# A change to a kernel

A Trainium2 kernel in raw Bass. Each change is traced through the code before it is run; then its result is given, and at the end why.

## The inputs

From the reference program:

~~~python
D_MODEL = 1024
BATCH = 1
SEQ = 512
DEPTH = 2
N_A_LAYERS = DEPTH // 2
N_B_LAYERS = DEPTH - N_A_LAYERS
HEAD_DIM = 64
ROPE_DIMS = HEAD_DIM // 4
ROPE_THETA = 500000.0
NORM_EPS = 1e-5
Q_BLOCK = 128
DIFF_HEADS = 6
DIFF_V_DIM = 2 * HEAD_DIM
DIFF_QK_WIDTH = DIFF_HEADS * 2 * HEAD_DIM
DIFF_V_WIDTH = DIFF_HEADS * DIFF_V_DIM
MEM_TOKENS = 256
MEM_HEADS = 4
MEM_Q_WIDTH = MEM_HEADS * HEAD_DIM
DIL_GROUPS = ((128, 1), (512, 4), (2048, 16))
DIL_HEADS = 12
DIL_BLOCK = 128
DIL_QK_WIDTH = len(DIL_GROUPS) * DIL_HEADS * HEAD_DIM
A_IN_WIDTH = 2 * DIFF_QK_WIDTH + DIFF_V_WIDTH + MEM_Q_WIDTH
B_IN_WIDTH = DIL_QK_WIDTH + MEM_Q_WIDTH
MIX_OUT_WIDTH = DIFF_V_WIDTH + MEM_Q_WIDTH
PEER_HEADS = 8
PEER_N_KEYS = 128
PEER_N_EXPERTS = PEER_N_KEYS ** 2
PEER_TOPK = 16
PEER_QUERY_DIM = 256
PEER_HALF = PEER_QUERY_DIM // 2
PEER_CHUNK = 128
kernel_name = "hybrid_diffattn_dilated_peer_yoco"
_drawn_inputs = setup_inputs
def setup_inputs(seed: int = 0) -> dict:
    key = jax.random.key(seed)
    ks = jax.random.split(key, 18)
    f32 = jnp.float32
    def nrm(k, shape, scale):
        return jax.random.normal(k, shape, f32) * scale
    def gain(k, shape):
        return 1.0 + 0.02 * jax.random.normal(k, shape, f32)
    D = D_MODEL
    return {
        "x": nrm(ks[0], (BATCH, SEQ, D), 1.0),
        "mem": nrm(ks[1], (BATCH, MEM_TOKENS, D), 1.0),
        "norm_mix": gain(ks[2], (DEPTH, D)),
        "a_w_in": nrm(ks[3], (N_A_LAYERS, D, A_IN_WIDTH), D ** -0.5),
        "a_lambda": nrm(ks[4], (N_A_LAYERS, 4, HEAD_DIM), 0.1),
        "a_subln": gain(ks[5], (N_A_LAYERS, DIFF_V_DIM)),
        "b_w_in": nrm(ks[6], (N_B_LAYERS, D, B_IN_WIDTH), D ** -0.5),
        "norm_mem": gain(ks[7], (DEPTH, D)),
        "w_mem_kv": nrm(ks[8], (DEPTH, D, 2 * MEM_Q_WIDTH), D ** -0.5),
        "w_out": nrm(ks[9], (DEPTH, MIX_OUT_WIDTH, D), MIX_OUT_WIDTH ** -0.5),
        "norm_ffn": gain(ks[10], (DEPTH, D)),
        "peer_wq": nrm(ks[11], (DEPTH, D, PEER_HEADS * PEER_QUERY_DIM), D ** -0.5),
        "peer_keys": nrm(ks[12], (DEPTH, PEER_HEADS, 2, PEER_N_KEYS, PEER_HALF), PEER_HALF ** -0.5),
        "peer_u": nrm(ks[13], (DEPTH, PEER_N_EXPERTS, D), D ** -0.5),
        "peer_v": nrm(ks[14], (DEPTH, PEER_N_EXPERTS, D), PEER_TOPK ** -0.5),
        "shared_norm": gain(ks[15], (D,)),
        "shared_w_kv": nrm(ks[16], (D, 2 * DIL_QK_WIDTH), D ** -0.5),
        "final_norm": gain(ks[17], (D,)),
    }
def setup_inputs(seed=0):
    import zlib
    import numpy as np
    out = dict(_drawn_inputs(seed))
    spreads = {}
    factors = {'a_lambda': 3.219,
     'norm_mem': 7.605,
     'shared_norm': 7.251,
     'final_norm': 8.28,
     'a_subln': 2.968,
     'norm_ffn': 2.975}
    for name, (base, spread) in spreads.items():
        noise = np.random.default_rng([zlib.crc32(name.encode()), seed]).standard_normal(out[name].shape)
        drawn = base * np.exp(spread * noise) if base else spread * noise
        out[name] = jnp.asarray(drawn.astype(out[name].dtype))
    for name, factor in factors.items():
        out[name] = (out[name] * factor).astype(out[name].dtype)
    return out
~~~

## The kernel

This version passes the check below. Parts that the changes do not touch are left out, as marked.

~~~python
import math
from contextlib import ExitStack
import numpy as np
import concourse.bass as bass
from concourse import mybir
F32 = mybir.dt.float32
F32R = mybir.dt.float32r
BF16 = mybir.dt.bfloat16
U32 = mybir.dt.uint32
ALU = mybir.AluOpType
ACT = mybir.ActivationFunctionType
AX = mybir.AxisListType
ds = bass.ds
P = 128
D = 1024
S = 512
M = 256
HD = 64
KC = D // P
TT = S // P
MT = M // P
EPS = 1e-5
ROPE_DIMS = HD // 4
THETA = 500000.0
DIFF_HEADS = 6
MEM_HEADS = 4
DIL_HEADS = 12
DIL = 4
# ... lines 29 to 32 left out
NEG = -1e30
PARTNER = [(i + ROPE_DIMS // 2) % ROPE_DIMS if i < ROPE_DIMS else i for i in range(32)]
HEADS = 8
TOPK = 16
NK = 128
LOWEST = -3.4e38
# ... lines 39 to 41 left out
TB = 32
NTB = S // TB
G_MIX0, G_MIX1, G_MEM0, G_MEM1, G_FFN0, G_FFN1, G_SHARED = range(7)
class Steps:
    def __init__(self, eng, sem):
        self.eng, self.sem, self.n, self.turn = eng, sem, 0, 0
    def mark(self, ins):
        ins.then_inc(self.sem, 1)
        self.n += 1
    def wait(self):
        self.eng.wait_ge(self.sem, self.turn + self.n)
# ... lines 53 to 55 left out
class Side:
    def __init__(self, st, pairs):
        self.pairs = pairs
        self.loaded = [st.sem(f"side{n}") for n in range(len(pairs))]
    def start(self, sp):
        for (dst, src), sem in zip(self.pairs, self.loaded):
            sp.dma_start(dst, src).then_inc(sem, 16)
    def wait(self, sp):
        for sem in self.loaded:
            sp.wait_ge(sem, 16)
class Stage:
    def __init__(self, nc, name):
        self.nc, self.name, self.ctx, self.sems = nc, name, ExitStack(), []
    def sb(self, name, shape, dt=F32, side=None):
        return self.ctx.enter_context(self.nc.sbuf_tensor(f"{self.name}_{name}", shape, dt, side=side))
    def ps(self, name, shape, dt=F32):
        return self.ctx.enter_context(self.nc.psum_tensor(f"{self.name}_{name}", shape, dt))
    def sem(self, name):
        self.sems.append(self.nc.alloc_semaphore(f"{self.name}_{name}"))
        return self.sems[-1]
    def __enter__(self):
        return self
    def __exit__(self, kind, *_):
        if kind is None and self.sems:
            self.nc.clear_and_free_semaphores(self.sems)
            self.nc.all_engine_barrier(sem_only=True)
        self.ctx.close()
def load_stage(nc, name, pairs):
    with Stage(nc, name) as st:
        loaded = [st.sem(f"loaded{n}") for n in range(len(pairs))]
        with nc.Block() as block:
            @block.sync
            def _(sp):
                for n, (dst, src) in enumerate(pairs):
                    sp.dma_start(dst, src).then_inc(loaded[n], 16)
                for sem in loaded:
                    sp.wait_ge(sem, 16)
def rstd_stage(nc, name, src, width, out, side=()):
    n_src = len(src)
    with Stage(nc, name) as st:
        junk = st.sb("junk", [P, width])
        ssq = st.sb("ssq", [P, n_src])
        squared, meaned, rooted, done = [st.sem(s) for s in ("squared", "meaned", "rooted", "done")]
        side = Side(st, side)
        with nc.Block() as block:
            @block.sync
            def _(sp):
                side.start(sp)
                side.wait(sp)
            @block.vector
            def _(dve):
                for n in range(n_src):
                    if n:
                        dve.wait_ge(squared, n)
                    dve.tensor_tensor_reduce(junk[:, :], src[n], src[n], 1.0, 0.0, ALU.mult, ALU.add,
                                             ssq[:, n:n + 1]).then_inc(squared, 1)
                dve.wait_ge(squared, n_src)
                dve.tensor_scalar(ssq[:, :], ssq[:, :], 1.0 / width, EPS, ALU.mult, ALU.add).then_inc(meaned, 1)
                dve.wait_ge(rooted, 1)
                dve.reciprocal(out, ssq[:, :]).then_inc(done, 1)
                dve.wait_ge(done, 1)
            @block.scalar
            def _(act):
                act.wait_ge(meaned, 1)
                act.activation(ssq[:, :], ssq[:, :], ACT.Sqrt).then_inc(rooted, 1)
def turn_stage(nc, name, ident, parts, out, gain, rstd=None, norm=True, side=()):
    out_hi, out_lo = out
    n_part = len(parts)
    with Stage(nc, name) as st:
        diag = st.sb("diag", [P, n_part, P]) if rstd is not None else None
        junk = st.sb("junk", [P, 2, D]) if rstd is not None and norm else None
        ssq = st.sb("ssq", [P, n_part]) if rstd is not None and norm else None
        bank = st.ps("bank", [P, 4, 512])
        squared, meaned, rooted, inverted, diag_ready, turned, hi_ready, moved = [
            st.sem(s) for s in ("squared", "meaned", "rooted", "inverted", "diag_ready", "turned", "hi_ready",
# ... lines 131 to 133 left out
        side = Side(st, side)
# ... lines 135 to 138 left out
        with nc.Block() as block:
            @block.sync
            def _(sp):
                side.start(sp)
                side.wait(sp)
            @block.tensor
            def _(pe):
                for f in range(KC):
                    if f >= 4:
                        pe.wait_ge(moved, f - 3)
                    for n, (view, _) in enumerate(parts):
# ... lines 150 to 152 left out
                        else:
                            if f == 0:
                                pe.wait_ge(diag_ready, n + 1)
                            last = pe.matmul(to, rows, diag[:, n, :], start=True, stop=True)
                    last.then_inc(turned, 1)
# ... lines 158 to 196 left out
def feature_proj_stage(nc, name, w_dram, first, n_tiles, h, cols, out, rope=None, plain=None, side=()):
# ... lines 198 to 207 left out
        bank = st.ps("bank", [P, 2, 512])
        w_loaded = [st.sem(f"w_loaded{u}") for u in range(2)]
        hi_ready, lo_ready, summed, bank_free = [
            st.sem(s) for s in ("hi_ready", "lo_ready", "summed", "bank_free")]
# ... lines 212 to 216 left out
        side = Side(st, side)
# ... lines 218 to 233 left out
            def _(act):
                with act.Fori(0, turns) as i:
                    for u in range(2):
                        act.wait_ge(w_loaded[u], i * 16 + 16)
                        act.wait_ge(summed, i * 2 + (u + 1))
                        for s in range(2):
                            act.activation(half(w_hi, u, s), half(w, u, s), ACT.Copy).then_inc(hi_ready, 1)
            @block.gpsimd
            def _(pool):
                with pool.Fori(0, turns) as i:
                    for u in range(2):
                        for s in range(2):
                            pool.wait_ge(hi_ready, i * 4 + (2 * u + s + 1))
                            pool.tensor_tensor(half(w_lo, u, s), half(w, u, s), half(w_hi, u, s).bitcast(F32),
                                               ALU.subtract).then_inc(lo_ready, 1)
# ... lines 249 to 302 left out
def token_proj_stage(nc, name, w_dram, first, n_chunks, cw, lhs, out, add=False, side=()):
    tiles = len(lhs)
# ... lines 305 to 310 left out
        bank = st.ps("bank", [P, 4, 512])
        w_loaded = [[st.sem(f"w_loaded{u}_{s}") for s in range(NS)] for u in range(2)]
        hi_ready, lo_ready, summed, moved = [st.sem(s) for s in ("hi_ready", "lo_ready", "summed", "moved")]
        side = Side(st, side)
# ... lines 315 to 318 left out
            def _(sp):
                for c in range(n_chunks):
                    if c >= 2:
                        sp.wait_ge(lo_ready, (c - 1) * NS)
                    for s in range(NS):
                        at = slice(s * KS, (s + 1) * KS)
                        sp.dma_start(w[:, c % 2, at, :], w_dram[first + c, :, at, :]).then_inc(w_loaded[c % 2][s], 16)
                side.start(sp)
                side.wait(sp)
            @block.scalar
            def _(act):
                for c in range(n_chunks):
                    if c >= 2:
                        act.wait_ge(summed, (c - 1) * tiles)
                    for s in range(NS):
                        act.wait_ge(w_loaded[c % 2][s], 16 * (c // 2 + 1))
                        act.activation(piece(w_hi, c, s), piece(w, c, s), ACT.Copy).then_inc(hi_ready, 1)
            @block.gpsimd
            def _(pool):
                for c in range(n_chunks):
                    for s in range(NS):
                        pool.wait_ge(hi_ready, c * NS + s + 1)
                        pool.tensor_tensor(piece(w_lo, c, s), piece(w, c, s), piece(w_hi, c, s).bitcast(F32),
                                           ALU.subtract).then_inc(lo_ready, 1)
# ... lines 343 to 357 left out
            def _(dve):
                for c in range(n_chunks):
                    for t in range(tiles):
                        n = c * tiles + t
                        dve.wait_ge(summed, n + 1)
                        to = out(t, c)
                        if add:
                            dve.tensor_tensor(to, bank[:, n % 4, 0:cw], to, ALU.add).then_inc(moved, 1)
                        else:
                            dve.tensor_copy(to, bank[:, n % 4, 0:cw]).then_inc(moved, 1)
def attention_stage(nc, name, ident, units, width, vw, neg_lam=None, side=()):
# ... lines 369 to 376 left out
        t_ps = st.ps("t_ps", [P, 2, 512])
        o_ps = st.ps("o_ps", [P, 2, 512])
        scored, maxed, biased, exped, mixed, turned, t_moved, valued, o_moved, own = [
            st.sem(s) for s in ("scored", "maxed", "biased", "exped", "mixed", "turned", "t_moved",
                                "valued", "o_moved", "own")]
# ... lines 382 to 390 left out
        side = Side(st, side)
        with nc.Block() as block:
            @block.sync
            def _(sp):
                side.start(sp)
                side.wait(sp)
# ... lines 397 to 418 left out
                def turn(n, b):
                    fr = comb[:, n % 2, b * P:(b + 1) * P] if diff else \
                        e[:, n % 2, b // 4, (b % 4) * P:(b % 4 + 1) * P]
                    mm = pe.transpose(t_ps[:, b // 4, (b % 4) * P:(b % 4 + 1) * P], fr, ident[:, :])
                    if b == len(units[n][1]) - 1:
                        mm.then_inc(turned, 1)
# ... lines 425 to 538 left out
    tiles = TT
# ... lines 540 to 546 left out
        bank = st.ps("bank", [P, 4, 512])
        w_loaded = [[st.sem(f"w_loaded{u}_{s}") for s in range(NS)] for u in range(2)]
        hi_ready, lo_ready, summed, moved, spread = [
            st.sem(s) for s in ("hi_ready", "lo_ready", "summed", "moved", "spread")]
        with nc.Block() as block:
            @block.sync
            def _(sp):
                for c in range(n_chunks):
                    if c >= 2:
                        sp.wait_ge(lo_ready, (c - 1) * KC)
                    for s in range(NS):
                        at = slice(s * KS, (s + 1) * KS)
                        sp.dma_start(w[:, c % 2, at, :], w_dram[c, :, at, :]).then_inc(w_loaded[c % 2][s], 16)
# ... lines 560 to 593 left out
                def lower(c, k):
                    dve.wait_ge(hi_ready, c * KC + k + 1)
                    dve.scalar_tensor_tensor(out=w_lo[:, c % 2, k, :], in0=w[:, c % 2, k, :], scalar=gain(k),
                                             in1=w_hi[:, c % 2, k, :].bitcast(F32), op0=ALU.mult,
                                             op1=ALU.subtract).then_inc(lo_ready, 1)
# ... lines 599 to 608 left out
def dilated_stage(nc, name, ident, ident_b, masks, h, w_dram, gain, rope, v, mem, o, mix_dram):
# ... lines 610 to 621 left out
    cos, sin = rope
    mem_kT, mem_v = mem
# ... lines 624 to 632 left out
    with Stage(nc, name) as st:
# ... lines 634 to 636 left out
        q_memT = st.sb("q_memT", [P, MT, S])
# ... lines 638 to 645 left out
        both = st.sb("both", [P, 2, 2, DIL, 2, W])
# ... lines 647 to 651 left out
        part = st.sb("part", [P, 2, DIL, 2, HD])
        bank = st.ps("bank", [P, 2, 512])
        s_ps = st.ps("s_ps", [P, 2, 2, HALF])
        t_ps = st.ps("t_ps", [P, 2, 512])
# ... lines 656 to 659 left out
            st.sem(s) for s in ("hi_ready", "lo_ready", "summed", "bank_free", "shuffled", "sin_ready", "rot_done",
                                "scored", "maxed", "biased", "exped", "turned", "t_moved", "valued", "inverted",
                                "o_moved", "near_stored", "near_loaded", "shifted", "cexped", "combined", "own")]
# ... lines 663 to 667 left out
        with nc.Block() as block:
            @block.sync
            def _(sp):
                def load(m):
                    sp.dma_start(w[:, m % 2, :, :], w_dram[m]).then_inc(w_loaded[m % 2], 16)
# ... lines 673 to 754 left out
                def turn(n):
                    pe.wait_ge(exped, n + 1)
                    if n:
                        pe.wait_ge(t_moved, n)
                    for hh in range(2):
                        for b in range(4):
                            mm = pe.transpose(t_ps[:, hh, b * P:(b + 1) * P],
                                              e[:, n % 2, hh, b // 2, (b % 2) * P:(b % 2 + 1) * P], ident[:, :])
                    mm.then_inc(turned, 1)
# ... lines 764 to 817 left out
            def _(dve):
                step = Steps(dve, own)
                def lower(K):
                    m, k = K // KC, K % KC
                    dve.wait_ge(hi_ready, K + 1)
                    dve.scalar_tensor_tensor(out=w_lo[:, m % 2, k, :], in0=w[:, m % 2, k, :], scalar=gain(m, k),
                                             in1=w_hi[:, m % 2, k, :].bitcast(F32), op0=ALU.mult,
                                             op1=ALU.subtract).then_inc(lo_ready, 1)
# ... lines 826 to 857 left out
                def finish(n):
# ... lines 859 to 861 left out
                    dve.reciprocal(rec[:, :, :], stat_at(n, 1)).then_inc(inverted, 1)
                    dve.wait_ge(inverted, n + 1)
# ... lines 864 to 871 left out
                def shift(i):
# ... lines 873 to 877 left out
                    dve.tensor_tensor(below[:, 1, :, :], far[:, :, :, HD], peak[:, :, :],
                                      ALU.subtract).then_inc(shifted, 1)
                def combine(i):
# ... lines 881 to 886 left out
                    wide = [P, DIL, 2, HD]
# ... lines 888 to 892 left out
                    dve.tensor_tensor(o[:, :, 2 * i * HD:2 * (i + 1) * HD].rearrange("p r (h c) -> p r h c", c=HD),
                                      part[:, 0, :, :, :], part[:, 1, :, :, :], ALU.add).then_inc(combined, 1)
# ... lines 895 to 904 left out
                for K in range(KC):
                    lower(K)
                for K in range(LEAD * KC):
                    rope_turn(K)
                    lower(K + KC)
                for s in range(UNITS + 3):
# ... lines 911 to 914 left out
                    if 0 <= s - 3 < UNITS:
                        finish(s - 3)
                    for K in range(first_step(s), first_step(s + 1)):
                        rope_turn(K)
                        if K + KC < KSTEPS:
                            lower(K + KC)
                    if s == DENSE:
                        sines(TILES - 1)
                        rotate(TILES - 1)
                    if s >= 9 and (s - 9) % UP == 0:
                        shift((s - 9) // UP)
# ... lines 926 to 952 stand in the diff
        ss = st.sb("ss", [P, TT * DIFF_HEADS])
        own, meaned, rooted = st.sem("own"), st.sem("meaned"), st.sem("rooted")
        with nc.Block() as block:
            @block.vector
            def _(dve):
                step = Steps(dve, own)
                view = o[:, :, 0:DIFF_HEADS * P]
                step(dve.tensor_tensor(sq[:, :, :], view, view, ALU.mult))
                for t in range(TT):
                    step.mark(dve.tensor_reduce(ss[:, t * DIFF_HEADS:(t + 1) * DIFF_HEADS],
                                                sq[:, t, :].rearrange("p (h c) -> p h c", c=P), AX.X, ALU.add))
                step(dve.tensor_scalar(gain_out, gain, 1.0 - LAMBDA_INIT, None, ALU.mult))
                dve.tensor_scalar(ss[:, :], ss[:, :], 1.0 / P, EPS, ALU.mult, ALU.add).then_inc(meaned, 1)
                dve.wait_ge(rooted, 1)
                step(dve.reciprocal(ss[:, :], ss[:, :]))
                for t in range(TT):
# ... lines 969 to 974 left out
            def _(act):
                act.wait_ge(meaned, 1)
                act.activation(ss[:, :], ss[:, :], ACT.Sqrt).then_inc(rooted, 1)
NQ = 2 * HEADS
# ... lines 979 to 981 left out
NR = 4
NH = 3
RG = 6
TD = TT - 1
SD = TD * P
NTD = SD // TB
def peer_stage(nc, name, ident, iota16, iota2, h, ring, src, x, rstd, rows_of, drams):
    BATCH = 8
    GROUP = 4
    PIECES = 3
# ... lines 992 to 1000 left out
    wq, keys, u_dram, v_dram = src
    u_rows, v_rows, gain_row = rows_of
    g_dram, h_dram, x_dram = drams
    x_hi, x_lo = h
    raw, hi, lo = ring
# ... lines 1006 to 1040 left out
    with Stage(nc, name) as st:
# ... lines 1042 to 1054 left out
            cols = early.sb("cols", [P, 2, PIECES, BATCH // 2, NK, 2], BF16)
# ... lines 1056 to 1081 left out
            t_ps = early.ps("t_ps", [P, 512])
# ... lines 1083 to 1089 left out
        bank = st.ps("bank", [P, TD, 2, 512])
        loaded = [st.sem(f"loaded{r}") for r in range(NR)]
# ... lines 1092 to 1117 left out
        with nc.Block() as block:
            @block.sync
            def _(sp):
                def load(n):
                    wait_lo(sp, n - NR)
                    sp.dma_start(raw[:, n % NR, :], block_source(n)).then_inc(loaded[n % NR], 16)
# ... lines 1124 to 1159 left out
                def lower(m):
                    pool.wait_ge(hi_ready, m + 1)
                    pool.tensor_tensor(lo[:, m % NH, :], raw[:, m % NR, :], hi[:, m % NH, :].bitcast(F32),
                                       ALU.subtract).then_inc(lo_pool, 1)
# ... lines 1164 to 1286 left out
                def upper_w(c):
                    if c >= 2:
                        act.wait_ge(summed, FRONT + CH * (c - 1))
                    for s in range(2):
                        act.wait_ge(weighted, 2 * c + s + 1)
                        act.activation(half_of(w_hi, c, s), half_of(w_raw, c, s), ACT.Copy).then_inc(w_hi_ready, 1)
# ... lines 1293 to 1313 left out
            def _(dve):
# ... lines 1315 to 1439 left out
                def lower(m):
                    dve.wait_ge(hi_ready, m + 1)
                    dve.tensor_tensor(lo[:, m % NH, :], raw[:, m % NR, :], hi[:, m % NH, :].bitcast(F32),
                                      ALU.subtract).then_inc(lo_dve, 1)
# ... lines 1444 to 1470 left out
                def lower_w(c, s):
                    dve.wait_ge(w_hi_ready, 2 * c + s + 1)
                    dve.tensor_tensor(half_of(w_lo, c, s), half_of(w_raw, c, s), half_of(w_hi, c, s).bitcast(F32),
                                      ALU.subtract).then_inc(w_lo_ready, 1)
# ... lines 1475 to 1510 left out
                dve.wait_ge(x_loaded, 16)
                dve.wait_ge(used, 2 * PAIRS)
                for a in range(2):
                    if a:
                        dve.wait_ge(added, 1)
                    dve.tensor_tensor(x[:, 0, :], acc[:, a, :], x[:, 0, :], ALU.add).then_inc(added, 1)
                dve.wait_ge(summed, BLOCKS)
                for t in range(TD):
                    to = x[:, t + 1, :]
                    dve.tensor_tensor(to, bank[:, t, :, :].rearrange("p a b -> p (a b)"), to,
                                      ALU.add).then_inc(added, 1)
                dve.wait_ge(added, TD + 2)
def final_stage(nc, x, rstd, gain_rows, out):
    with Stage(nc, "final") as st:
        y = st.sb("y", [P, TT, D])
        scaled, stored = st.sem("scaled"), [st.sem(f"stored{t}") for t in range(TT)]
        with nc.Block() as block:
            @block.vector
            def _(dve):
                for t in range(TT):
                    dve.scalar_tensor_tensor(out=y[:, t, :], in0=x[:, t, :], scalar=rstd[:, t:t + 1],
                                             in1=gain_rows[:, :], op0=ALU.mult, op1=ALU.mult).then_inc(scaled, 1)
            @block.sync
            def _(sp):
                for t in range(TT):
                    sp.wait_ge(scaled, t + 1)
                    sp.dma_start(out[t * P:(t + 1) * P, :], y[:, t, :]).then_inc(stored[t], 16)
                for t in range(TT):
                    sp.wait_ge(stored[t], 16)
def trunk(nc, a, out):
    with ExitStack() as ctx:
        def sb(name, shape, dt=F32):
            return ctx.enter_context(nc.sbuf_tensor(name, shape, dt))
        x = sb("x", [P, TT, D])
        ident = sb("ident", [P, P])
        ident_b = sb("ident_b", [P, P], BF16)
        iota_row = sb("iota_row", [P, P])
        iota2 = sb("iota2", [P, NK, 2], BF16)
        cos = sb("cos", [P, S])
        sin = sb("sin", [P, S])
        causal = sb("causal", [P, P], BF16)
        masks = sb("masks", [P, 2, 4 * P], BF16)
        gains = sb("gains", [P, 7, KC])
        subln = sb("subln", [P, 2])
        rstd = sb("rstd", [P, TT])
        neg_lam = sb("neg_lam", [P, 1])
        x_dram = nc.dram_tensor("stream", (P, TT, D), F32).ap()
# ... lines 1558 to 1617 stand in the diff
                def columns(t):
                    def at(f):
                        if not strided:
                            return None
                        if f < DIL_HEADS * HD // P:
                            return [p[:, f, t::DIL] for p in oT]
                        return [p[:, f, t * P:(t + 1) * P] for p in oT]
                    return at
                turn_stage(nc, f"o{layer}t", ident, [(o[:, t, :], columns(t)) for t in range(TT)], oT, gain)
                token_proj_stage(nc, f"o{layer}w", a[f"w_out{layer}"], 0, 2, 512, token_tiles(oT, TT),
                                 lambda t, c: x[:, t, c * 512:(c + 1) * 512], add=True)
        def peer(layer):
            with Stage(nc, f"peer{layer}") as st:
                h = pair(st, "x")
                ring = (st.sb("raw", [P, NR, D]), st.sb("hi", [P, NH, D], F32R), st.sb("lo", [P, NH, D], F32R))
                src = (a[f"w_peer_q{layer}"], a[f"keys{layer}"], a[f"u{layer}"], a[f"v{layer}"])
                x_to_h(f"f{layer}", G_FFN0 + layer, h,
                       side=[(ring[0][:, n, :], src[0][n]) for n in range(NR)] + [(x_dram, x[:, :, :])])
# ... lines 1636 to 1656 stand in the diff
                        n = (t + 1) * P
                        units.append((
                            [(512 * p, qT[p * HD:(p + 1) * HD, h, t * P:(t + 1) * P],
                              kT[p * HD:(p + 1) * HD, h, 0:n], (causal[:, :], t * P, ident_b[:, :]))
                             for p in range(2)],
                            [v[:, b, h * P:(h + 1) * P] for b in range(t + 1)],
# ... lines 1663 to 1669 stand in the diff
            mem = (st.sb("mem_kT", [P, MT, M]), st.sb("mem_v", [P, MT, M]))
# ... lines 1671 to 1681 stand in the diff
                o = st.sb("o", [P, TT, D], side="right")
                def gain(m, k):
                    which = G_SHARED if m >= MT and (m - MT) % 6 < 3 else G_MIX1
                    return gains[:, which, k:k + 1]
                dilated_stage(nc, "ba", ident, ident_b, masks, h, a["w_b_mix"], gain, (cos, sin), v, mem, o,
                              mix_dram)
            mix_out(1, o, lambda f: None, True)
        peer(1)
        gain_rows = sb("gain_rows", [P, D])
        rstd_stage(nc, "fin", [x[:, t, :] for t in range(TT)], D, rstd[:, :],
                   side=[(gain_rows[:, :], a["final"].broadcast_to([P, D]))])
        final_stage(nc, x, rstd, gain_rows, out)
def shape_constants():
    f4 = np.float32
    half = ROPE_DIMS // 2
    inv = (f4(THETA) ** (-np.arange(0, ROPE_DIMS, 2, dtype=f4) / f4(ROPE_DIMS))).astype(f4)
    ang = (np.arange(S, dtype=f4)[:, None] * inv[None, :]).astype(f4)
    cos = np.ones((P, S), f4)
    sin = np.zeros((P, S), f4)
    for h in range(P // HD):
        for d in range(half):
            lo, hi = h * HD + d, h * HD + half + d
# ... lines 1704 to 1707 left out
    causal = np.where(k <= q, 0.0, NEG)
    masks = np.zeros((P, 2, 4 * P), f4)
# ... lines 1710 to 1714 left out
    return {
        "c_ident": np.eye(P, dtype=f4),
        "c_iota": np.tile(np.arange(P, dtype=f4)[None, :], (P, 1)), "c_cos": cos, "c_sin": sin,
# ... lines 1718 to 1731 left out
        at = [(g * DIL_HEADS + 2 * i) * HD for g in range(3)]
# ... lines 1733 to 1766 left out
~~~

## The check

Each version is built for the chip and then run in the instruction-level simulator with its race detector on. The run must end, and the outputs must be finite and agree with the reference within bounds. A version can fail by a data race, a semaphore race, a deadlock, NaN or inf, wrong values, a read of memory that it has not written, or a refusal by the build. The simulator fills memory that was never written with NaN and refuses most reads of bytes that still belong to an earlier tile.

## Change 1, to the kernel above

~~~diff
--- before.py
+++ after.py
@@ -926,27 +926,222 @@
                     if s >= 10 and (s - 10) % UP == 0:
                         combine((s - 10) // UP)
                 dve.wait_ge(combined, PAIRS)
-def lambda_stage(nc, lam_rows, neg_lam):
-    with Stage(nc, "lam") as st:
-        junk = st.sb("junk", [P, HD])
+def front_stage(nc, a, consts, x, gains, rstd, h, mem0, mem_dram):
+    PIECE = KC * P
+    PIECES = 8
+    RP = 4
+    x_hi, x_lo = h
+    ident, loads, narrowed, lam_rows, neg_lam = consts
+    def piece_source(q):
+        layer, kind, half = q // 4, q // 2 % 2, q % 2
+        if kind == 0:
+            return a[f"w_mem_k{layer}"][half]
+        return a[f"w_mem_v{layer}"][0][:, half * (KC // 2):(half + 1) * (KC // 2), :]
+    def flat(t):
+        return t.rearrange("p a b -> p (a b)")
+    with Stage(nc, "front") as st:
+        memx = st.sb("memx", [P, MT, D])
+        junk = st.sb("junk", [P, 2, D])
+        ssq = st.sb("ssq", [P, MT + TT])
+        mrstd = st.sb("mrstd", [P, MT])
+        diag = st.sb("diag", [P, MT + TT, P])
+        mem = [[st.sb(f"mem{layer}_{n}", [P, KC, M], F32R) for n in range(2)] for layer in range(2)]
+        raw = st.sb("raw", [P, RP, PIECE])
+        w = [st.sb(f"w{n}", [P, PIECES, PIECE], F32R) for n in range(2)]
+        mem1 = st.sb("mem1", [P, 2, MT, M])
         dots = st.sb("dots", [P, 2])
-        dotted, exped, own = st.sem("dotted"), st.sem("exped"), st.sem("own")
+        t_ps = st.ps("t_ps", [P, 4, 512])
+        bank = st.ps("bank", [P, 4, 512])
+        mem_loaded = [st.sem(f"mem_loaded{t}") for t in range(MT)]
+        x_loaded = [st.sem(f"x_loaded{t}") for t in range(TT)]
+        raw_loaded = [st.sem(f"raw_loaded{q}") for q in range(RP)]
+        ident_loaded, gains_loaded = st.sem("ident_loaded"), st.sem("gains_loaded")
+        loaded = [st.sem(f"loaded{n}") for n in range(len(loads))]
+        (mem_squared, x_squared, mem_meaned, x_meaned, mem_rooted, x_rooted, inverted, diag_ready, turned, hi_ready,
+         moved, w_hi_ready, w_lo_ready, summed, taken, stored, dotted, lam_exped, own) = [st.sem(s) for s in (
+             "mem_squared", "x_squared", "mem_meaned", "x_meaned", "mem_rooted", "x_rooted", "inverted", "diag_ready",
+             "turned", "hi_ready", "moved", "w_hi_ready", "w_lo_ready", "summed", "taken", "stored", "dotted",
+             "lam_exped", "own")]
         with nc.Block() as block:
+            @block.sync
+            def _(sp):
+                def load(q):
+                    if q >= RP:
+                        sp.wait_ge(w_lo_ready, q - RP + 1)
+                    sp.dma_start(raw[:, q % RP, :].rearrange("p (k f) -> p k f", k=piece_source(q).shape[1]),
+                                 piece_source(q)).then_inc(raw_loaded[q % RP], 16)
+                for t in range(MT):
+                    sp.dma_start(memx[:, t, :], a["mem"][0][t * P:(t + 1) * P, :]).then_inc(mem_loaded[t], 16)
+                sp.dma_start(ident[:, :], a["c_ident"]).then_inc(ident_loaded, 16)
+                sp.dma_start(gains[:, :, :], a["gains"]).then_inc(gains_loaded, 16)
+                for t in range(TT):
+                    sp.dma_start(x[:, t, :], a["x"][0][t * P:(t + 1) * P, :]).then_inc(x_loaded[t], 16)
+                for q in range(RP):
+                    load(q)
+                for (to, fr), sem in zip(loads, loaded):
+                    sp.dma_start(to, fr).then_inc(sem, 16)
+                for q in range(RP, PIECES):
+                    load(q)
+                sp.wait_ge(taken, 8)
+                sp.dma_start(mem_dram, mem1[:, :, :, :]).then_inc(stored, 16)
+                sp.wait_ge(stored, 16)
+            @block.tensor
+            def _(pe):
+                def turn(f, tiles, first, n):
+                    if n >= 4:
+                        pe.wait_ge(moved, n - 3)
+                    for t, tile in enumerate(tiles):
+                        if f == 0:
+                            pe.wait_ge(diag_ready, first + t + 1)
+                        mm = pe.matmul(t_ps[:, n % 4, t * P:(t + 1) * P], tile[:, f * P:(f + 1) * P],
+                                       diag[:, first + t, :], start=True, stop=True)
+                    mm.then_inc(turned, 1)
+                def keys(layer, m):
+                    n = 4 * layer + m
+                    pe.wait_ge(w_lo_ready, 4 * layer + m + 1)
+                    if n >= 4:
+                        pe.wait_ge(taken, n - 3)
+                    for k in range(KC):
+                        at = slice(m * PIECE + k * P, m * PIECE + (k + 1) * P)
+                        for s, (u, b) in enumerate(((0, 0), (1, 0), (0, 1))):
+                            mm = pe.matmul(bank[:, n % 4, 0:M], w[u][:, 4 * layer + m, k * P:(k + 1) * P],
+                                           mem[layer][b][:, k, :], start=(k == 0 and s == 0),
+                                           stop=(k == KC - 1 and s == 2))
+                    mm.then_inc(summed, 1)
+                def values(layer, t):
+                    n = 4 * layer + 2 + t
+                    pe.wait_ge(w_lo_ready, 4 * layer + 4)
+                    if n >= 4:
+                        pe.wait_ge(taken, n - 3)
+                    for k in range(KC):
+                        q, at = 4 * layer + 2 + k // (KC // 2), k % (KC // 2) * M
+                        for s, (u, b) in enumerate(((0, 0), (1, 0), (0, 1))):
+                            mm = pe.matmul(bank[:, n % 4, 0:M], mem[layer][b][:, k, t * P:(t + 1) * P],
+                                           w[u][:, q, at:at + M], start=(k == 0 and s == 0),
+                                           stop=(k == KC - 1 and s == 2))
+                    mm.then_inc(summed, 1)
+                pe.wait_ge(ident_loaded, 16)
+                for f in range(KC):
+                    turn(f, [memx[:, t, :] for t in range(MT)], 0, f)
+                for f in range(KC):
+                    turn(f, [x[:, t, :] for t in range(TT)], MT, KC + f)
+                pe.wait_ge(moved, KC)
+                for layer in range(2):
+                    for m in range(MT):
+                        keys(layer, m)
+                    for t in range(MT):
+                        values(layer, t)
+            @block.scalar
+            def _(act):
+                def upper_w(q):
+                    act.wait_ge(raw_loaded[q % RP], 16 * (q // RP + 1))
+                    act.activation(w[0][:, q, :], raw[:, q % RP, :], ACT.Copy).then_inc(w_hi_ready, 1)
+                act.wait_ge(mem_loaded[1], 16)
+                act.activation(junk[:, 1, :], memx[:, 1, :], ACT.Square, accum_out=ssq[:, 1:2]).then_inc(mem_squared, 1)
+                act.wait_ge(mem_meaned, 1)
+                act.activation(ssq[:, 0:MT], ssq[:, 0:MT], ACT.Sqrt).then_inc(mem_rooted, 1)
+                for n, t in enumerate((1, 3)):
+                    act.wait_ge(x_loaded[t], 16)
+                    if n == 0:
+                        act.wait_ge(mem_squared, MT)
+                    else:
+                        act.wait_ge(x_squared, 2)
+                    act.activation(junk[:, 1, :], x[:, t, :], ACT.Square,
+                                   accum_out=ssq[:, MT + t:MT + t + 1]).then_inc(x_squared, 1)
+                act.wait_ge(x_meaned, 1)
+                act.activation(ssq[:, MT:MT + TT], ssq[:, MT:MT + TT], ACT.Sqrt).then_inc(x_rooted, 1)
+                act.wait_ge(gains_loaded, 16)
+                for f in range(KC):
+                    act.wait_ge(turned, f + 1)
+                    for layer in range(2):
+                        act.activation(mem[layer][0][:, f, :], t_ps[:, f % 4, 0:M], ACT.Copy,
+                                       scale=gains[:, G_MEM0 + layer, f:f + 1]).then_inc(hi_ready, 1)
+                    if f % 2:
+                        upper_w(f // 2)
+                for f in range(KC):
+                    act.wait_ge(turned, KC + f + 1)
+                    act.activation(x_hi[:, f, :], t_ps[:, f % 4, :], ACT.Copy,
+                                   scale=gains[:, G_MIX0, f:f + 1]).then_inc(hi_ready, 1)
+                    if f % 2:
+                        upper_w(RP + f // 2)
+                act.wait_ge(dotted, 2)
+                act.activation(dots[:, :], dots[:, :], ACT.Exp).then_inc(lam_exped, 1)
             @block.vector
             def _(dve):
+                step = Steps(dve, own)
+                def lower_w(q):
+                    dve.wait_ge(w_hi_ready, q + 1)
+                    dve.tensor_tensor(w[1][:, q, :], raw[:, q % RP, :], w[0][:, q, :].bitcast(F32),
+                                      ALU.subtract).then_inc(w_lo_ready, 1)
+                def lower(lo, hi, fr, gain):
+                    return dve.scalar_tensor_tensor(out=lo, in0=fr, scalar=gain, in1=hi.bitcast(F32), op0=ALU.mult,
+                                                    op1=ALU.subtract)
+                def take(n):
+                    layer, kind, t = n // 4, n // 2 % 2, n % 2
+                    to = mem1[:, kind, t, :] if layer else mem0[kind][:, t, :]
+                    dve.wait_ge(summed, n + 1)
+                    dve.tensor_copy(to, bank[:, n % 4, 0:M]).then_inc(taken, 1)
+                dve.wait_ge(mem_loaded[0], 16)
+                dve.tensor_tensor_reduce(junk[:, 0, :], memx[:, 0, :], memx[:, 0, :], 1.0, 0.0, ALU.mult, ALU.add,
+                                         ssq[:, 0:1]).then_inc(mem_squared, 1)
+                dve.wait_ge(mem_squared, MT)
+                dve.tensor_scalar(ssq[:, 0:MT], ssq[:, 0:MT], 1.0 / D, EPS, ALU.mult, ALU.add).then_inc(mem_meaned, 1)
+                for n, t in enumerate((0, 2)):
+                    dve.wait_ge(x_loaded[t], 16)
+                    if n:
+                        dve.wait_ge(x_squared, 2)
+                    dve.tensor_tensor_reduce(junk[:, 0, :], x[:, t, :], x[:, t, :], 1.0, 0.0, ALU.mult, ALU.add,
+                                             ssq[:, MT + t:MT + t + 1]).then_inc(x_squared, 1)
+                    if n == 0:
+                        dve.wait_ge(mem_rooted, 1)
+                        dve.reciprocal(mrstd[:, :], ssq[:, 0:MT]).then_inc(inverted, 1)
+                        dve.wait_ge(inverted, 1)
+                        dve.wait_ge(ident_loaded, 16)
+                        for m in range(MT):
+                            dve.tensor_scalar(diag[:, m, :], ident[:, :], mrstd[:, m:m + 1], None,
+                                              ALU.mult).then_inc(diag_ready, 1)
+                dve.wait_ge(x_squared, TT)
+                dve.tensor_scalar(ssq[:, MT:MT + TT], ssq[:, MT:MT + TT], 1.0 / D, EPS, ALU.mult,
+                                  ALU.add).then_inc(x_meaned, 1)
+                dve.wait_ge(x_rooted, 1)
+                dve.reciprocal(rstd[:, :], ssq[:, MT:MT + TT]).then_inc(inverted, 1)
+                dve.wait_ge(inverted, 2)
+                for t in range(TT):
+                    dve.tensor_scalar(diag[:, MT + t, :], ident[:, :], rstd[:, t:t + 1], None,
+                                      ALU.mult).then_inc(diag_ready, 1)
+                dve.wait_ge(gains_loaded, 16)
+                for f in range(KC):
+                    for layer in range(2):
+                        dve.wait_ge(hi_ready, 2 * f + layer + 1)
+                        ins = lower(mem[layer][1][:, f, :], mem[layer][0][:, f, :], t_ps[:, f % 4, 0:M],
+                                    gains[:, G_MEM0 + layer, f:f + 1])
+                        if layer:
+                            ins.then_inc(moved, 1)
+                    if f % 2:
+                        lower_w(f // 2)
+                for f in range(KC):
+                    dve.wait_ge(hi_ready, 2 * KC + f + 1)
+                    lower(x_lo[:, f, :], x_hi[:, f, :], t_ps[:, f % 4, :], gains[:, G_MIX0, f:f + 1]).then_inc(moved, 1)
+                    if f % 2:
+                        lower_w(RP + f // 2)
+                for n in range(4):
+                    take(n)
+                for sem in loaded:
+                    dve.wait_ge(sem, 16)
+                for to, fr in narrowed:
+                    dve.tensor_copy(to, fr)
                 for n in range(2):
-                    dve.tensor_tensor_reduce(junk[:, :], lam_rows[:, 2 * n * HD:(2 * n + 1) * HD],
+                    dve.tensor_tensor_reduce(junk[:, 0, 0:HD], lam_rows[:, 2 * n * HD:(2 * n + 1) * HD],
                                              lam_rows[:, (2 * n + 1) * HD:(2 * n + 2) * HD], 1.0, 0.0,
                                              ALU.mult, ALU.add, dots[:, n:n + 1]).then_inc(dotted, 1)
                     dve.wait_ge(dotted, n + 1)
-                dve.wait_ge(exped, 1)
-                step = Steps(dve, own)
+                dve.wait_ge(lam_exped, 1)
                 step(dve.tensor_tensor(neg_lam, dots[:, 1:2], dots[:, 0:1], ALU.subtract))
                 step(dve.tensor_scalar(neg_lam, neg_lam, -LAMBDA_INIT, None, ALU.add))
-            @block.scalar
-            def _(act):
-                act.wait_ge(dotted, 2)
-                act.activation(dots[:, :], dots[:, :], ACT.Exp).then_inc(exped, 1)
+                for n in range(4, 8):
+                    take(n)
+                dve.wait_ge(moved, 2 * KC)
+                dve.wait_ge(taken, 8)
 def subln_stage(nc, o, gain, gain_out):
     with Stage(nc, "subln") as st:
         sq = st.sb("sq", [P, TT, DIFF_HEADS * P])
@@ -1558,60 +1753,24 @@
         g_dram = nc.dram_tensor("gates", (P, NTD, NK + 2, TB), F32).ap()
         h_dram = nc.dram_tensor("hiddens", (NCH, P, CH, SD), F32).ap()
         mix_dram = nc.dram_tensor("near", (DIL_HEADS // 2, S, 2 * (HD + 2)), F32).ap()
-        def narrow(pairs):
-            with nc.Block() as block:
-                @block.vector
-                def _(dve):
-                    for to, fr in pairs:
-                        dve.tensor_copy(to, fr)
-        with Stage(nc, "start") as st:
-            wide = st.sb("wide", [P, P])
-            wide_masks = st.sb("wide_masks", [P, 2, 4 * P])
-            lam_rows = st.sb("lam_rows", [P, 4 * HD])
-            load_stage(nc, "first", [
-                (x[:, :, :], a["x"][0].rearrange("(t p) d -> p t d", p=P)),
-                (ident[:, :], a["c_ident"]), (iota_row[:, :], a["c_iota"]),
-                (cos[:, :], a["c_cos"]), (sin[:, :], a["c_sin"]),
-                (gains[:, :, :], a["gains"]), (subln[:, 0:1], a["subln"]), (wide[:, :], a["c_causal"]),
-                (wide_masks[:, :, :], a["c_masks"]),
-                (lam_rows[:, :], a["lam"].broadcast_to([P, 4 * HD])),
-            ])
-            narrow([(causal[:, :], wide[:, :]), (ident_b[:, :], ident[:, :]),
-                    (masks[:, :, :], wide_masks[:, :, :]),
-                    (iota2[:, :, :], iota_row[:, :].unsqueeze(2).broadcast_to([P, NK, 2]))])
-            lambda_stage(nc, lam_rows, neg_lam[:, :])
-        def pair(st, name, cols=S):
-            return st.sb(name + "_hi", [P, KC, cols], F32R), st.sb(name + "_lo", [P, KC, cols], F32R)
+        mem_dram = nc.dram_tensor("mem_kv", (P, 2, MT, M), F32).ap()
+        def pair(st, name, cols=S, side=None):
+            return [st.sb(name + part, [P, KC, cols], F32R, side) for part in ("_hi", "_lo")]
         def x_to_h(name, which, h, again=False, side=()):
             turn_stage(nc, name + "t", ident, [(x[:, t, :], lambda f: None) for t in range(TT)],
                        h, lambda f: gains[:, which, f:f + 1], rstd[:, :], not again, side)
         def token_tiles(h, n):
             return [lambda c, k, part, t=t: h[part][:, k, t * P:(t + 1) * P] for t in range(n)]
-        def memory_load(memx):
-            return [(memx[:, :, :], a["mem"][0].rearrange("(t p) d -> p t d", p=P))]
-        def memory_keys(layer, memx, kT, v):
-            with Stage(nc, f"mem{layer}") as st:
-                mem = pair(st, "mem", M)
-                mrstd = st.sb("mrstd", [P, MT])
-                turn_stage(nc, f"m{layer}t", ident, [(memx[:, t, :], lambda f: None) for t in range(MT)],
-                           mem, lambda f: gains[:, G_MEM0 + layer, f:f + 1], mrstd[:, :])
-                feature_proj_stage(nc, f"m{layer}k", a[f"w_mem_k{layer}"], 0, 2, mem, M, kT)
-                token_proj_stage(nc, f"m{layer}v", a[f"w_mem_v{layer}"], 0, 1, M, token_tiles(mem, MT),
-                                 lambda t, c: v[:, t, :])
-        def memory_attention(layer, memx, o, q_memT):
-            with Stage(nc, f"matt{layer}") as st:
-                kT = st.sb("kT", [P, MT, M])
-                v = st.sb("v", [P, MT, M])
-                memory_keys(layer, memx, kT, v)
-                units = []
-                for h in range(MEM_HEADS):
-                    r0 = (h % 2) * HD
-                    for t in range(TT):
-                        units.append((
-                            [(0, q_memT[r0:r0 + HD, h // 2, t * P:(t + 1) * P], kT[r0:r0 + HD, h // 2, :], None)],
-                            [v[:, b, h * HD:(h + 1) * HD] for b in range(MT)],
-                            o[:, t, D - M + h * HD:D - M + (h + 1) * HD]))
-                attention_stage(nc, f"m{layer}a", ident, units, M, HD)
+        def memory_attention(kT, v, o, q_memT):
+            units = []
+            for h in range(MEM_HEADS):
+                r0 = (h % 2) * HD
+                for t in range(TT):
+                    units.append((
+                        [(0, q_memT[r0:r0 + HD, h // 2, t * P:(t + 1) * P], kT[r0:r0 + HD, h // 2, :], None)],
+                        [v[:, b, h * HD:(h + 1) * HD] for b in range(MT)],
+                        o[:, t, D - M + h * HD:D - M + (h + 1) * HD]))
+            attention_stage(nc, "m0a", ident, units, M, HD)
         def mix_out(layer, o, gain, strided):
             with Stage(nc, f"out{layer}") as st:
                 oT = pair(st, "oT")
@@ -1636,21 +1795,32 @@
                 peer_stage(nc, f"p{layer}", ident, iota_row[:, 0:TOPK], iota2, h, ring, src, x, rstd,
                            (a[f"u_rows{layer}"], a[f"v_rows{layer}"], a[f"ffn{layer}"].broadcast_to([P, D])), (g_dram, h_dram, x_dram))
         with Stage(nc, "layer0") as st:
+            mem0 = [st.sb(name, [P, MT, M]) for name in ("mem_kT", "mem_v")]
+            a_in = Stage(nc, "a_in")
+            h = pair(a_in, "h", side="right")
+            with Stage(nc, "start") as st2:
+                wide = st2.sb("wide", [P, P])
+                wide_masks = st2.sb("wide_masks", [P, 2, 4 * P])
+                lam_rows = st2.sb("lam_rows", [P, 4 * HD])
+                front_stage(nc, a, (ident, [
+                    (iota_row[:, :], a["c_iota"]), (cos[:, :], a["c_cos"]), (sin[:, :], a["c_sin"]),
+                    (subln[:, 0:1], a["subln"]), (wide[:, :], a["c_causal"]), (wide_masks[:, :, :], a["c_masks"]),
+                    (lam_rows[:, :], a["lam"].broadcast_to([P, 4 * HD])),
+                ], [
+                    (causal[:, :], wide[:, :]), (ident_b[:, :], ident[:, :]), (masks[:, :, :], wide_masks[:, :, :]),
+                    (iota2[:, :, :], iota_row[:, :].unsqueeze(2).broadcast_to([P, NK, 2])),
+                ], lam_rows, neg_lam[:, :]), x, gains, rstd, h, mem0, mem_dram)
             o = st.sb("o", [P, TT, D])
             q_memT = st.sb("q_memT", [P, MT, S])
-            memx = st.sb("memx", [P, MT, D])
             NA = DIFF_HEADS
             with Stage(nc, "diff") as st2:
                 qkT = st2.sb("qkT", [P, 2 * NA, S])
                 qT, kT = qkT[:, 0:NA, :], qkT[:, NA:, :]
                 v = st2.sb("v", [P, TT, NA * P])
-                with Stage(nc, "a_in") as st3:
-                    h = pair(st3, "h")
-                    x_to_h("a0", G_MIX0, h)
-                    feature_proj_stage(nc, "aqk", a["w_a_feat"], 0, 2 * NA, h, S, qkT,
-                                       (cos, sin), q_memT)
-                    token_proj_stage(nc, "av", a["w_a_tok"], 0, 2, 384, token_tiles(h, TT),
-                                     lambda t, c: v[:, t, c * 384:(c + 1) * 384], side=memory_load(memx))
+                feature_proj_stage(nc, "aqk", a["w_a_feat"], 0, 2 * NA, h, S, qkT, (cos, sin), q_memT)
+                token_proj_stage(nc, "av", a["w_a_tok"], 0, 2, 384, token_tiles(h, TT),
+                                 lambda t, c: v[:, t, c * 384:(c + 1) * 384])
+                a_in.ctx.close()
                 units = []
                 for h in range(NA):
                     for t in range(TT):
@@ -1663,7 +1833,7 @@
                             o[:, t, h * P:(h + 1) * P], n))
                 attention_stage(nc, "aa", ident, units, None, P, neg_lam[:, :])
                 subln_stage(nc, o, subln[:, 0:1], subln[:, 1:2])
-            memory_attention(0, memx, o, q_memT)
+            memory_attention(*mem0, o, q_memT)
             mix_out(0, o, lambda f: subln[:, 1:2] if f < NA else None, False)
         peer(0)
         with Stage(nc, "layer1") as st:
@@ -1671,11 +1841,9 @@
             NT = 3 * DIL_HEADS * HD // P
             with Stage(nc, "dil") as st2:
                 h = pair(st2, "h")
-                with Stage(nc, "memory1") as st3:
-                    memx = st3.sb("memx", [P, MT, D])
-                    turn_stage(nc, "sht", ident, [(x[:, t, :], lambda f: None) for t in range(TT)], h,
-                               lambda f: None, rstd[:, :], side=memory_load(memx))
-                    memory_keys(1, memx, *mem)
+                turn_stage(nc, "sht", ident, [(x[:, t, :], lambda f: None) for t in range(TT)], h,
+                           lambda f: None, rstd[:, :],
+                           side=[(tile[:, :, :], mem_dram[:, n, :, :]) for n, tile in enumerate(mem)])
                 v = st2.sb("v", [P, TT, NT * P])
                 value_stage(nc, "sv", a["w_shared_v"], lambda k: gains[:, G_SHARED, k:k + 1], 6, 384, h, 2,
                             lambda t, c: v[:, t, c * 384:(c + 1) * 384])
~~~

### Trace

1. The hunks in order.
 - `lambda_stage` becomes `front_stage`. It adds SBUF `memx`, `junk`, `ssq`, `mrstd`, `diag`, `mem`, `raw`, `w`, `mem1`, `dots`, and PSUM `t_ps` and `bank` of 4 banks each. It also adds one set of semaphores and programs for SP, PE, ACT and DVE.
 - `trunk` loses `narrow`, `load_stage`, `memory_load` and `memory_keys`, and gains `mem_dram`. `pair` gets a side.
 - Layer 0 allocates `mem0`, puts `h` on the right, runs the front and later calls `a_in.ctx.close()`.
 - Memory attention takes `*mem0`.
 - Layer 1 fills `mem` from `mem_dram` as a side load of `sht`.

2. Space. The printed persistent tensors come to 16384 (`x`) + 512 + 256 + 512 + 512 + 2048 + 2048 + 256 + 2048 + 224 + 8 + 16 + 4 = 24828 bytes per partition.
 - `mem0` is 4096, `h` 32768, and the start tensors 512 + 4096 + 1024 = 5632.
 - The front is `memx` 8192, `junk` 8192, `ssq` 24, `mrstd` 8, `diag` 3072, `mem` 32768, `raw` 16384, `w` 65536, `mem1` 4096 and `dots` 8, so 138280.
 - The total is 205604. About 208 KiB, or 212992 bytes, is usable, which leaves some 7 KiB. PSUM is 4 + 4 = 8 banks, exactly full.

3. Sums of squares: can two engines feeding one semaphore confuse a wait? `mem_squared` reaches 2 from one DVE and one ACT increment, and waiters ask for `MT`, which is both.
 - For `x_squared`, DVE squares tile 0 and ACT tile 1. Before tiles 2 and 3 each engine waits for 2.
 - Neither second trip can add early, so 2 can only mean tiles 0 and 1. `dve.wait_ge(x_squared, TT)` then needs all four.
 - The same waits protect each engine's half of `junk`. ACT uses `junk[:, 1]`, DVE uses `junk[:, 0]`, and the lambda reductions start after 4.

4. Statistics chain. `mem_meaned` releases ACT's Sqrt, `mem_rooted` releases the reciprocal, and `dve.wait_ge(inverted, 1)` stands before `mrstd` is used as a pointer scalar. The x chain has `x_meaned`, `x_rooted` and `inverted` 2. These close the same-engine stale-read hazard that the Trainium skill's VectorE page gives for a statistic used as a scalar operand.

5. Does PE read `memx` or `x` before they land? Its first turn waits `diag_ready` 1 and 2. Those follow `inverted`, which follows `mem_squared` 2, which follows both `mem_loaded` waits. The x turns wait `diag_ready` 3 to 6, behind all four `x_loaded` waits. `ident_loaded` is waited by DVE and by PE.

6. `t_ps` slots. Turn n=4 writes slot 0 after `moved` 1, n=8 waits 5, and n=15 waits 12. For memory feature f, ACT makes the two highs (`hi_ready` 2f+1 and 2f+2). DVE makes two lows, and `moved` rises at the second. So slot reuse follows ACT's second read and DVE's second read.

7. The layer-0 low has no increment: is it ordered before PE reads `mem[0][1]`? DVE issues it before the layer-1 low that raises `moved`. The skill calls VectorE's queue strict FIFO, and the later low cannot start before the earlier one has drained. `pe.wait_ge(moved, KC)` needs f=7's second low. The order rests on one DVE stream completing in sequence.

8. A bank question in the same loop. After `hi_ready` 2f+1, DVE may read `t_ps[:, f % 4, 0:M]` for layer 0 while ACT reads those columns for layer 1; no line separates the two reads.
 - The Trainium skill's PSUM page says ScalarE and VectorE reads of one bank and quadrant collide on silicon, even read against read. This is a real chip hazard.
 - Nothing writes the slot meanwhile, so the bytes are the same for both. As a data race it has no writer. Whether the race detector reports two reads is not settled by the code, so this stays open.
 - In the x loop ACT reads a slot once and then moves on, so it does not recur.

9. Weight pieces. q=0,1 are key halves, 2,3 value halves, and 4 to 7 layer 1. A key piece is `KC`×128 = 1024 columns; a value piece is 4×256 = 1024.
 - Load q=4 waits `w_lo_ready` 1, after DVE's subtraction of piece 0, itself after ACT's copy. q=7 waits 4. ACT waits 16, then 32, on `raw_loaded`. No slot has two loads in flight.
 - `w` keeps all eight pieces, so nothing there is overwritten.

10. Projections. `keys(0,0)` waits `w_lo_ready` 1, `values(0,t)` waits 4, and layer 1 waits 5, 6 and 8.
 - `values` with k=5 uses q = 2+1 and columns 256 to 511, which is the row block `piece_source` loaded.
 - Bank slot n%4 is reused after `taken` n-3: n=4 waits 1 and n=7 waits 4. Each group is 24 matmuls, with start on the first and stop on the last, alone in its bank.
 - `take(2)` writes `mem0[1][:, 0, :]`; `take(7)` writes `mem1[:, 1, 1, :]`. Shapes match at 256 columns.

11. Can the engines deadlock? ACT's x loop needs piece 4, which needs `lower_w(0)` in DVE's memory loop at f=1, after ACT's `upper_w(0)` at f=1. DVE's `take(0)` needs PE's keys, behind turns that ACT and DVE have drained. ACT's final `dotted` wait depends on DVE's takes 0 to 3, which need nothing later from ACT. DVE then waits `lam_exped` while PE may hold at n=8 at most. There is no cycle.

12. Removed waits. The old `load_stage` waited for every input. Now `for sem in loaded` precedes the narrowing copies, and the lambda rows are among those loads. `gains_loaded` is waited by ACT and DVE, and the narrow copies end before the block's last waits on the same engine. SP ends on `stored` 16, so `mem_dram` has landed long before layer 1.

13. Operands. DVE's low takes one PSUM tensor, one SBUF tensor and an SBUF pointer scalar, within the one-PSUM-input rule. ACT's Square with `accum_out` writes one SBUF column per tile. GpSimd is unused here, and no DMA touches PSUM.

14. `h` lifetime. `a_in.ctx.close()` follows `token_proj_stage`, whose exit has an all-engine barrier. The units loop rebinds `h` only after that. In layer 1, `mem_dram[:, n, :, :]` matches `[P, MT, M]`, and `side.wait` ends `sht` before `dilated_stage`.

15. Weighing. Waits, counts, shapes and space close. The riskiest new access is the unordered pair of ACT and DVE reads of one `t_ps` bank in step 8. It changes no value, and `moved` together with `pe.wait_ge(moved, n - 3)` keeps writers away. The forecast is a pass, with a bank-conflict report as the main alternative.

Verdict before the run: it passes the check (chance of passing: 74 in 100).

### Result

The version failed with a data race.

~~~text
PsumBankConflict: PSUM bank conflict (core 0): DVE READ(front_t_ps) and the earlier Activation READ(front_t_ps) both use PSUM bank 0, partitions 0-31, and nothing orders them: the earlier instruction is Activation instruction #7 and engine DVE is only synchronized with Activation instructions through #6.
Prior Instruction I-373 : ACT Activation out=[dt.float32r@front_mem1_0_set:[[2048, 128], [1, 256]]] in=[dt.float32@front_t_ps_set:[[2048, 128], [1, 256]], 0, dt.float32@gains_set+24:[[56, 128], [1, 1]], 0] func=ActivationFunctionType.Copy  update:S[front_hi_ready]++1
Current Instruction I-457 : DVE TensorScalarPtr wait:S[front_hi_ready]>=1 out=[dt.float32r@front_mem0_1_set:[[2048, 128], [1, 256]]] in=[dt.float32@front_t_ps_set:[[2048, 128], [1, 256]], dt.float32@gains_set+16:[[56, 128], [1, 1]], dt.float32@front_mem0_0_set:[[2048, 128], [1, 256]]] op0=AluOpType.mult reverse0=False op1=AluOpType.subtract reverse1=False apply_transpose=False is_tensor_scalar_addr=False is_scalar_tensor_tensor=True is_tensor_tensor_scan=False negate_second_output=False 
~~~

## Trying a fix

Step 8 found this fault: Activation I-373 (layer-1 high, `gains_set+24`, raising `front_hi_ready` to 2) and DVE I-457 (layer-0 low, `hi_ready>=1`) both read `t_ps` bank 0. DVE must wait for `2 * f + 2`; the x loop reads each slot once on ACT.

~~~diff
--- before.py
+++ after.py
@@ -1113,5 +1113,5 @@
                 for f in range(KC):
                     for layer in range(2):
-                        dve.wait_ge(hi_ready, 2 * f + layer + 1)
+                        dve.wait_ge(hi_ready, 2 * f + 2)
                         ins = lower(mem[layer][1][:, f, :], mem[layer][0][:, f, :], t_ps[:, f % 4, 0:M],
                                     gains[:, G_MEM0 + layer, f:f + 1])
~~~

Both ACT reads of slot `f % 4` now finish before either DVE read. ACT returns to that bank only after a new turn, which waits for `moved`, raised by DVE's second low. ACT makes both highs without waiting for DVE's lows of that feature, so no cycle arises; counts and space stay unchanged. The remaining risk is a second fault hidden by the early stop, in the projections, the right-side allocation or layer 1; it looks modest. Chance of passing: 86 in 100.

The patched version passed the check.

The pass confirms that DVE's wait for `2 * f + 2` orders both ACT reads of the slot before DVE's; the patched version was not run on a chip. It cures the fault and gives up only the overlap of DVE's layer-0 low with ACT's layer-1 copy, which was the fault. Raising `hi_ready` only at the layer-1 copy, with DVE's counts in both loops lowered to match, should also order the reads, since ACT issues the layer-0 copy first; that version was not run.

## Why change 1 failed

The Trainium skill's PSUM page decides the case: two different engines on one bank and quadrant must be kept apart in time, reads against reads included.

Before the change, `memory_keys` called `turn_stage` once per layer, each time with one output pair and one gain. A slot there likely had one ACT reader to wait for, though that stage's copies are left out. The merged loop reads each slot twice on ACT.

A chip would be harmed if the reads overlap. The skill measured ScalarE read with VectorE read as `PSUM_COLLISION`, mostly with wrong data.

The trace in hindsight. Step 8 reached the exact pair, cited the read-against-read rule and called it a real chip hazard, but left open whether the detector reports it. Step 15 then forecast a pass, with a bank-conflict report as the main alternative. Step 8's remark that the bytes are the same holds for what the bank stores and does not clear the pair. Step 15's "It changes no value" is false: it assumes that only a write can spoil a read, while the page cited in step 8 says that colliding readers mostly get wrong data. A wait that one of two ACT reads satisfies was enough to forecast the conflict.

Two smaller slips. Step 7's "the later low cannot start before the earlier one has drained" is too strong: the skill's VectorE page says that an instruction that is not held starts earlier. The layer-0 low without its own increment remains in the patched version, which passed. Step 11's "PE may hold at n=8 at most" is wrong, since n runs from 0 to 7. After takes 0 to 3 PE needs `taken` only up to 4, for n=7, so the absence of a cycle stands.

To carry over. When one engine reads a PSUM bank several times and a second engine reads the same bank, check that the second engine's wait counts all of the first engine's reads, or otherwise orders them. Two unordered reads by different engines, with no writer, still conflict when they share a bank and quadrant.
